# A change to a kernel

A Trainium2 kernel in Tile for eight cores. Each change is traced through the code before it is run; then its result is given, and at the end why.

## The inputs

From the reference program:

~~~python
D_MODEL = 1024
BATCH = 1
SEQ = 1024
DEPTH = 1
SSD_D_INNER = 1024
SSD_HEAD_DIM = 64
SSD_HEADS = SSD_D_INNER // SSD_HEAD_DIM
SSD_GROUPS = 2
SSD_D_STATE = 128
SSD_CONV = 4
SSD_CHUNK = 128
SSD_CONV_DIM = SSD_D_INNER + 2 * SSD_GROUPS * SSD_D_STATE
SSD_NORM_EPS = 1e-5
DA_HEADS = 8
DA_HEAD_DIM = 64
DA_WIDTH = DA_HEADS * 2 * DA_HEAD_DIM
ROPE_THETA = 500000.0
ROPE_DIM = DA_HEAD_DIM // 4
Q_BLOCK = 128
SUBLN_EPS = 1e-5
D_FF = 2816
FFN_CONV = 3
N_BRANCH = 2
NORM_EPS = 1e-6
IN_SPLITS = (
    SSD_D_INNER,
    SSD_D_INNER + SSD_CONV_DIM,
    SSD_D_INNER + SSD_CONV_DIM + SSD_HEADS,
    SSD_D_INNER + SSD_CONV_DIM + SSD_HEADS + DA_WIDTH,
    SSD_D_INNER + SSD_CONV_DIM + SSD_HEADS + 2 * DA_WIDTH,
    SSD_D_INNER + SSD_CONV_DIM + SSD_HEADS + 3 * DA_WIDTH,
)
IN_WIDTH = SSD_D_INNER + SSD_CONV_DIM + SSD_HEADS + 3 * DA_WIDTH + N_BRANCH * D_MODEL
kernel_name = 'hybrid_ssd_diffattn_gated_convffn'
~~~

The reference program's inputs, by name, type and shape, before any split over the cores:

~~~text
x: bfloat16 [1, 1024, 1024]
c: bfloat16 [1, 1024]
w_ada: bfloat16 [1, 1024, 6144]
b_ada: bfloat16 [1, 6144]
pre_norm1_w: bfloat16 [1, 1024]
w_in: bfloat16 [1, 1024, 7696]
conv_ssd_w: bfloat16 [1, 4, 1536]
conv_ssd_b: bfloat16 [1, 1536]
dt_bias: bfloat16 [1, 16]
a_log: bfloat16 [1, 16]
d_skip: bfloat16 [1, 16]
ssd_norm_w: bfloat16 [1, 1024]
w_ssd_o: bfloat16 [1, 1024, 1024]
lambda_q1: bfloat16 [1, 64]
lambda_k1: bfloat16 [1, 64]
lambda_q2: bfloat16 [1, 64]
lambda_k2: bfloat16 [1, 64]
subln_w: bfloat16 [1, 128]
w_attn_o: bfloat16 [1, 1024, 1024]
w_out: bfloat16 [1, 1024, 1024]
post_norm1_w: bfloat16 [1, 1024]
pre_norm2_w: bfloat16 [1, 1024]
w_up: bfloat16 [1, 1024, 5632]
conv_ffn_w: bfloat16 [1, 3, 5632]
conv_ffn_b: bfloat16 [1, 5632]
w_down: bfloat16 [1, 2816, 1024]
post_norm2_w: bfloat16 [1, 1024]
~~~

## The kernel

This version passes the check below.

~~~python
import numpy as np
import ml_dtypes
import concourse.bass as bass
import concourse.tile as tile
from concourse import mybir
AF = mybir.ActivationFunctionType
ALU = mybir.AluOpType
BF = mybir.dt.bfloat16
F32 = mybir.dt.float32
AX = mybir.AxisListType.X
ALL = [list(range(8))]
NEG = -1.0e30
def input_shard_spec():
    return {}
def _const_bf():
    p = np.arange(128)
    ident = np.eye(128)
    u = (p[:, None] <= p[None, :]).astype(np.float32)
    sl = (p[:, None] > p[None, :]).astype(np.float32)
    mq = np.where(p[None, :] > p[:, None], NEG, 0.0)
    mk = np.where(p[:, None] > p[None, :], NEG, 0.0)
    ones = np.ones((128, 128))
    return np.concatenate([ident, u, sl, mq, mk, ones], axis=1).astype(ml_dtypes.bfloat16)
def _const_q():
    p = np.zeros((128, 128))
    for s in range(2):
        for j in range(8):
            p[64 * s + 8 + j, 64 * s + j] = -1.0
            p[64 * s + j, 64 * s + 8 + j] = 1.0
    pos = np.arange(1024, dtype=np.float32)
    inv = np.power(np.float32(500000.0), -np.arange(0, 16, 2, dtype=np.float32) / np.float32(16.0)).astype(np.float32)
    ang = (inv[:, None] * pos[None, :]).astype(np.float32)
    co, si = np.ones((128, 1024)), np.zeros((128, 1024))
    for s in range(2):
        for j in range(2):
            co[64 * s + 8 * j:64 * s + 8 * j + 8] = np.cos(ang)
            si[64 * s + 8 * j:64 * s + 8 * j + 8] = np.sin(ang)
    return np.concatenate([p, co, si], axis=1).astype(ml_dtypes.bfloat16)
def kernel(tc, ins, outs):
    nc = tc.nc
    V, S, G, T, Y = nc.vector, nc.scalar, nc.gpsimd, nc.tensor, nc.sync
    out = outs[0]
    pid = nc.partition_id()
    def dep(inst, on):
        tc.add_manual_dep(
            inst.ins, on.ins.name,
            mybir.DependencyInfo(mybir.DependencyClass.Sync, mybir.DependencyReason.DATA),
            reason="stream")
    chain = []
    def stream(out_ap, in_ap, depth=3):
        i = Y.dma_start(out=out_ap, in_=in_ap)
        if len(chain) >= depth:
            dep(i, chain[-depth])
        chain.append(i)
        return i
    with tc.sbuf_pool(name="c", bufs=1) as cp, tc.sbuf_pool(name="w", bufs=1) as wp, \
            tc.sbuf_pool(name="t", bufs=2) as tp, tc.psum_pool(name="ps", bufs=3) as pp:
        def ps(shape, dt=F32, name="ps"):
            return pp.tile(shape, dt, tag="ps", name=name, bufs=3)
        def ps2(name="S"):
            return pp.tile([128, 1024], F32, tag="S", name=name, bufs=2)
        TAGS = {"qb": ("pT", 4), "qr": ("pT", 4), "b512": ("pT", 4), "jk5": ("jk", 2)}
        def tt(shape, dt, name, bufs=2):
            tag, bufs = TAGS.get(name, (name, bufs))
            return tp.tile(shape, dt, tag=tag, name=name, bufs=bufs)
        R2 = 54 * 1024
        PR = R2
        P2 = PR + 32 * 1024
        HR = P2 + 40 * 1024
        def at(shape, dt, name, off):
            return wp.tile(shape, dt, name=name, offset=off)
        ada1 = at([128, 8, 256], BF, "ada1", 0)
        xt = [at([128, 1024], BF, f"xt{i}", 4096 + 2048 * i) for i in range(8)]
        wbc = at([128, 8, 512], BF, "wbc", 20480)
        wqkv = at([128, 8, 386], BF, "wqkv", 28672)
        wxs = at([128, 8, 128], BF, "wxs", 34880)
        wz = at([128, 8, 128], BF, "wz", 36928)
        wg = at([128, 8, 256], BF, "wg", 38976)
        ada2 = at([128, 8, 512], BF, "ada2", 46 * 1024)
        wso = at([128, 8, 1024], BF, "wso", PR)
        wao = at([128, 8, 1024], BF, "wao", PR + 16384)
        wout = at([128, 8, 1024], BF, "wout", 36 * 1024)
        slots = [4096 * i for i in range(9)] + [P2 + 4096 * i for i in range(10)] + [PR + 4096 * i for i in range(8)]
        slots += [36 * 1024 + 4096 * i for i in range(4)] + [0, 4096]
        wup = [at([128, 8, 256], BF, f"wup{i}", slots[i]) for i in range(22)]
        wdn = [at([128, 2, 1024], BF, f"wdn{i}", slots[22 + i]) for i in range(11)]
        og = at([128, 8, 1024], BF, "og", 16384)
        hTo = at([128, 8, 131], BF, "hTo", 43072)
        dgx = [at([128, 128], BF, f"dg{i}", 45184 + 256 * i) for i in range(7)] + [cp.tile([128, 128], BF, name="dg7")]
        gsend = at([128, 8, 2, 128], BF, "gsend", HR + 16448)
        fT = at([128, 22, 128], BF, "fT", HR + 16448)
        xr = at([128, 1027], BF, "xr", P2)
        xc = at([128, 1024], F32, "xc", P2 + 2080)
        xth = at([128, 1024], BF, "xth", P2 + 6176)
        bsend = at([128, 8, 3, 128], BF, "bsend", P2 + 8224)
        bcx = at([128, 4, 128], F32, "bcx", P2 + 14368)
        dec = at([128, 2, 8, 128], BF, "dec", P2)
        cbm = at([128, 8, 128], BF, "cbm", P2 + 4096)
        pvb = at([128, 8, 128], BF, "pvb", P2 + 6144)
        xdt = at([128, 16, 64], BF, "xdt", P2 + 8192)
        xde = at([128, 16, 64], BF, "xde", P2 + 10240)
        lax = at([128, 8, 2, 64], BF, "lax", P2 + 12288)
        eaT = at([128, 1024], BF, "eaT", P2 + 14336)
        B0 = P2 + 16416
        kT = at([128, 1024], BF, "kT", B0)
        qT = at([128, 1024], BF, "qT", B0 + 2048)
        cq = at([128, 2048], BF, "cq", B0 + 4096)
        va = at([128, 8, 128], BF, "va", B0 + 8192)
        brecv = at([128, 8, 3, 128], BF, "brecv", B0 + 10272)
        sz = at([128, 1024], BF, "sz", B0 + 16416)
        xsT = at([128, 1024], BF, "xsT", B0 + 18464)
        ysend = at([128, 8, 128], BF, "ysend", B0 + 20512)
        hT = at([128, 8, 1027], BF, "hT", HR)
        x1 = at([128, 1024], F32, "x1", HR)
        yn = at([128, 8, 128], BF, "yn", HR + 4096)
        ms_ = at([128, 8, 128], BF, "ms_", HR + 6144)
        mT = at([128, 8, 128], BF, "mT", HR + 8192)
        x1b = at([128, 1024], BF, "x1b", HR + 10240)
        hT2 = at([128, 8, 130], BF, "hT2", HR + 12288)
        x2 = at([128, 1024], BF, "x2", HR + 14368)
        w_ada = ins["w_ada"][0]
        w_in = ins["w_in"][0]
        w_up = ins["w_up"][0]
        xd_ = ins["x"][0]
        def kp(ap):
            return ap.rearrange("(k p) n -> p k n", p=128)
        def r128(v):
            return v.rearrange("(k p) -> k p", p=128)
        t1 = cp.tile([106, 128], BF, name="t1")
        S.dma_start(out=t1[0:8, :], in_=r128(ins["c"][0]))
        xo = cp.tile([128, 1024], BF, name="xo")
        stream(xo[:], xd_[bass.ds(pid * 128, 128), :])
        cb = cp.tile([128, 768], BF, name="cb")
        S.dma_start(out=cb[:], in_=nc.inline_tensor(_const_bf(), name="cbf")[:, :])
        IDN, U, SL, MQ, MK, ONE = [cb[:, 128 * i:128 * i + 128] for i in range(6)]
        S.dma_start(out=t1[16:24, :], in_=r128(ins["pre_norm2_w"][0]))
        S.dma_start(out=t1[8:16, :], in_=r128(ins["pre_norm1_w"][0]))
        S.dma_start(out=t1[24:72, :], in_=r128(ins["b_ada"][0]))
        stream(ada1[:], kp(w_ada[:, bass.ds(pid * 256, 256)]))
        for i in range(8):
            stream(xt[i][:], xd_[128 * i:128 * i + 128, :], 4)
        for j, o in enumerate((2576, 3600)):
            stream(wqkv[:, :, 128 * j:128 * j + 128], kp(w_in[:, bass.ds(pid * 128 + o, 128)]))
        pq_ = cp.tile([128, 128], BF, name="pq_")
        cqd = nc.inline_tensor(_const_q(), name="cqd")
        Y.dma_start(out=pq_[:], in_=cqd[:, 0:128])
        stream(cq[:], cqd[:, 128:2176])
        stream(wqkv[:, :, 256:384], kp(w_in[:, bass.ds(pid * 128 + 4624, 128)]))
        stream(wqkv[:, :, 384:386], kp(w_in[:, bass.ds(pid * 2 + 2560, 2)]))
        stream(wbc[:], kp(w_in[:, 2048:2560]))
        stream(wxs[:], kp(w_in[:, bass.ds(pid * 128 + 1024, 128)]))
        stream(ada2[:], kp(w_ada[:, bass.ds(pid * 512 + 2048, 512)]))
        stream(wz[:], kp(w_in[:, bass.ds(pid * 128, 128)]))
        for j, o in enumerate((5648, 6672)):
            stream(wg[:, :, 128 * j:128 * j + 128], kp(w_in[:, bass.ds(pid * 128 + o, 128)]))
        def ld(w, n, depth=2):
            for q in range(4):
                stream(w[:, 2 * q:2 * q + 2, :], kp(ins[n][0][256 * q:256 * q + 256, :]), depth)
        def ld_up(i, depth=2):
            o = 256 * (i // 2) + 2816 * (i % 2)
            stream(wup[i][:], kp(w_up[:, o:o + 256]), depth)
        def ld_dn(i):
            stream(wdn[i][:], kp(ins["w_down"][0][256 * i:256 * i + 256, :]))
        ld(wso, "w_ssd_o")
        ld(wao, "w_attn_o")
        nhalf = cp.tile([128, 8], F32, name="nhalf")
        V.memset(nhalf[:], -0.5)
        def rsqrt(dst, src, scale, eps, name):
            n = src.shape[-1]
            tmp = tt([128, n], F32, "rs" + name)
            V.tensor_scalar(tmp[:], src, scale, eps, ALU.mult, ALU.add)
            G.tensor_tensor(dst, tmp[:], nhalf[:, 0:n], ALU.pow)
        pc = ps([128, 8], BF)
        T.transpose(pc[:], t1[0:8, :], IDN[0:8, 0:8])
        ct = cp.tile([128, 8], F32, name="ct")
        V.tensor_copy(ct[:], pc[:])
        cth = cp.tile([128, 8], F32, name="cth")
        S.activation(cth[:], ct[:], AF.Tanh, scale=0.5)
        csl = cp.tile([128, 8], BF, name="csl")
        V.scalar_tensor_tensor(csl[:], cth[:], 1.0, ct[:], ALU.add, ALU.mult)
        def modvec(wt, nb, name, extra=None):
            nt = nb + (extra is not None)
            ms = cp.tile([128, nt], F32, name="ms" + name)
            if extra is not None:
                extra(ms[:, nb:nt])
            pm = ps([128, nb])
            for j in range(nb):
                for k in range(8):
                    T.matmul(pm[:, j:j + 1], lhsT=wt[:, k, 128 * j:128 * j + 128], rhs=csl[:, k:k + 1], start=k == 0, stop=k == 7)
            V.tensor_scalar(ms[:, 0:nb], pm[:], 0.5, None, ALU.mult)
            mg = cp.tile([128, 8, nt], F32, name="mg" + name)
            with tc.collective(replica_groups=ALL, shared_outs=[mg[:]], sems=1) as cc:
                inc = cc.remote_dma_broadcast_einops(mg[:], ms[:], remote_sem=cc.sems[0], repeat="R p f -> S p R f")
                cc.wait_inc(cc.sems[0], inc, acquire=[mg[:]])
            return mg
        def own_scale(dst):
            ssx = cp.tile([128, 1], F32, name="ssx")
            jk = tt([128, 1024], BF, "jk")
            S.activation(jk[:], xo[:], AF.Square, accum_out=ssx[:])
            rsqrt(dst, ssx[:], 1.0 / 1024, 1e-6, "x")
        m1 = modvec(ada1, 2, "1", own_scale)
        pt0 = ps([128, 72], BF)
        T.transpose(pt0[:], t1[0:72, :], IDN[0:72, 0:72])
        PT0 = cp.tile([128, 72], F32, name="PT0")
        V.tensor_copy(PT0[:], pt0[:])
        wu = ps([128, 512])
        for _ in range(12):
            T.matmul(wu[:], lhsT=IDN, rhs=cb[:, 0:512], start=True, stop=True)
        V.memset(hT[:, :, 0:3], 0.0)
        sh1 = cp.tile([128, 8], F32, name="sh1")
        A1 = cp.tile([128, 8], F32, name="A1")
        for j in range(4):
            first_dg = V.tensor_scalar(dgx[j][:], IDN, m1[:, j, 2:3], None, ALU.mult)
        V.tensor_tensor(sh1[:].rearrange("p (r j) -> p r j", j=2), m1[:, 0:4, 0:2], PT0[:, 24:32].rearrange("p (r j) -> p r j", j=2), ALU.add)
        V.tensor_tensor(A1[:].rearrange("p (r j) -> p r j", j=2), m1[:, 4:8, 0:2], PT0[:, 32:40].rearrange("p (r j) -> p r j", j=2), ALU.add)
        V.scalar_tensor_tensor(A1[:], A1[:], 1.0, PT0[:, 8:16], ALU.add, ALU.mult)
        for j in range(4, 8):
            V.tensor_scalar(dgx[j][:], IDN, m1[:, j, 2:3], None, ALU.mult)
        for g in range(2):
            for k in range(8):
                if k % 4 == 0:
                    big = ps2()
                px = big[:, 512 * (k % 2):512 * (k % 2) + 512] if k % 4 < 2 else ps([128, 512])
                for i in range(4):
                    T.matmul(px[:, 128 * i:128 * i + 128], lhsT=xt[4 * g + i][:, 128 * k:128 * k + 128], rhs=dgx[4 * g + i][:], start=True, stop=True)
                dst = hT[:, k, 3 + 512 * g:3 + 512 * g + 512]
                if k % 2 == 0:
                    S.activation(dst, px[:, 0:512], AF.Identity, bias=sh1[:, k:k + 1], scale=A1[:, k:k + 1])
                else:
                    V.tensor_scalar(dst, px[:, 0:512], A1[:, k:k + 1], sh1[:, k:k + 1], ALU.mult, ALU.add)
        def rows(dst, src):
            dep(G.dma_start(out=dst, in_=src), first_dg)
        rows(t1[72:76, :], r128(ins["conv_ssd_b"][0, 1024:1536]))
        for j in range(4):
            rows(t1[76 + 4 * j:80 + 4 * j, :], r128(ins["conv_ssd_w"][0, j, 1024:1536]))
        rows(t1[92:93, :], ins["conv_ssd_b"][:, bass.ds(pid * 128, 128)])
        rows(t1[93:97, :], ins["conv_ssd_w"][0, :, bass.ds(pid * 128, 128)])
        rows(t1[97:105, :], r128(ins["ssd_norm_w"][0]))
        rows(t1[105:106, :], ins["subln_w"][:, :])
        lamv = cp.tile([128, 4, 64], BF, name="lamv")
        for j, n in enumerate(("lambda_q1", "lambda_k1", "lambda_q2", "lambda_k2")):
            rows(lamv[:, j, :], ins[n][0, :].partition_broadcast(128))
        dtv = cp.tile([128, 2, 2], BF, name="dtv")
        rows(dtv[:, 0, :], ins["dt_bias"][0, bass.ds(pid * 2, 2)].partition_broadcast(128))
        rows(dtv[:, 1, :], ins["a_log"][0, bass.ds(pid * 2, 2)].partition_broadcast(128))
        dsk = cp.tile([128, 1], BF, name="dsk")
        for h in range(2):
            rows(dsk[64 * h:64 * h + 64, :], ins["d_skip"][0, bass.ds(pid * 2 + h, 1)].partition_broadcast(64))
        pn_w = cp.tile([16, 128], BF, name="pn_w")
        rows(pn_w[0:8, :], r128(ins["post_norm1_w"][0]))
        rows(pn_w[8:16, :], r128(ins["post_norm2_w"][0]))
        t2 = cp.tile([88, 128], BF, name="t2")
        t3 = cp.tile([88, 128], BF, name="t3")
        for j in range(2):
            rows(t2[44 * j:44 * j + 44, :], r128(ins["conv_ffn_w"][0, j]))
        rows(t3[0:44, :], r128(ins["conv_ffn_w"][0, 2]))
        rows(t3[44:88, :], r128(ins["conv_ffn_b"][0]))
        pt = ps([128, 106], BF)
        T.transpose(pt[:], t1[:], IDN[0:106, 0:106])
        PT1 = cp.tile([128, 106], F32, name="PT1")
        V.tensor_copy(PT1[:], pt[:])
        hw = cp.tile([128, 25], F32, name="hw")
        V.tensor_scalar(hw[:], PT1[:, 72:97], 0.5, None, ALU.mult)
        def qk_proj(j, g):
            p_ = ps2()
            for k in range(8):
                T.matmul(p_[:, 0:512], lhsT=wqkv[:, k, 128 * j:128 * j + 128], rhs=hT[:, k, 3 + 512 * g:515 + 512 * g], start=k == 0, stop=k == 7)
            qb = tt([128, 512], BF, "qb")
            S.activation(qb[:], p_[:, 0:512], AF.Copy, scale=0.125 if j == 0 else 1.0)
            return qb
        def qk_rot(j, g, qb):
            dst = (qT, kT)[j]
            sl_ = slice(512 * g, 512 * g + 512)
            p2_ = ps([128, 512])
            T.matmul(p2_[:], lhsT=pq_[:], rhs=qb[:], start=True, stop=True)
            qr = tt([128, 512], BF, "qr")
            V.tensor_tensor(qr[:], p2_[:], cq[:, 1024 + 512 * g:1536 + 512 * g], ALU.mult)
            V.tensor_tensor(dst[:, sl_], qb[:], cq[:, sl_], ALU.mult)
            V.tensor_tensor(dst[:, sl_], dst[:, sl_], qr[:], ALU.add)
        dtr = cp.tile([128, 8, 2], F32, name="dtr")
        def v_tiles(i0, n):
            p_ = ps([128, 3, 130])
            for i in range(n):
                for k in range(8):
                    t0 = 3 + 128 * (i0 + i)
                    T.matmul(p_[:, i, :], lhsT=hT[:, k, t0:t0 + 128], rhs=wqkv[:, k, 256:386], start=k == 0, stop=k == 7)
            S.copy(va[:, i0:i0 + n, :], p_[:, 0:n, 0:128])
            V.tensor_copy(dtr[:, i0:i0 + n, :], p_[:, 0:n, 128:130])
        V.memset(xr[:, 0:3], 0.0)
        def xs_half(g):
            px = ps([128, 512])
            for k in range(8):
                T.matmul(px[:], lhsT=wxs[:, k, :], rhs=hT[:, k, 3 + 512 * g:515 + 512 * g], start=k == 0, stop=k == 7)
            S.copy(xr[:, 3 + 512 * g:515 + 512 * g], px[:])
            S.activation(xc[:, 512 * g:512 * g + 512], px[:], AF.Identity, bias=hw[:, 20:21], scale=hw[:, 24:25])
        def a2a(dst, src):
            with tc.collective(replica_groups=ALL, shared_outs=[dst], sems=1) as cc:
                inc = cc.remote_dma_broadcast_einops(dst, src, remote_sem=cc.sems[0], rearrange="R p S f -> S p R f")
                cc.wait_inc(cc.sems[0], inc, acquire=[dst])
        q0 = qk_proj(0, 0)
        k0 = qk_proj(1, 0)
        qk_rot(0, 0, q0)
        q1 = qk_proj(0, 1)
        qk_rot(1, 0, k0)
        k1 = qk_proj(1, 1)
        qk_rot(0, 1, q1)
        v_tiles(0, 3)
        qk_rot(1, 1, k1)
        V.tensor_copy(hTo[:], hT[:, :, bass.ds(pid * 128, 131)])
        for b2 in range(2):
            pb = ps([128, 2, 131])
            for j in range(2):
                b = 2 * b2 + j
                for k in range(8):
                    T.matmul(pb[:, j, :], lhsT=wbc[:, k, 128 * b:128 * b + 128], rhs=hTo[:, k, :], start=k == 0, stop=k == 7)
            for j in range(2):
                b = 2 * b2 + j
                S.activation(bcx[:, b, :], pb[:, j, 3:131], AF.Identity, bias=hw[:, b:b + 1], scale=hw[:, 16 + b:17 + b])
                for tap in range(3):
                    V.scalar_tensor_tensor(bcx[:, b, :], pb[:, j, tap:tap + 128], hw[:, 4 + 4 * tap + b:5 + 4 * tap + b], bcx[:, b, :], ALU.mult, ALU.add)
        bct = cp.tile([128, 4, 128], BF, name="bct")
        S.activation(bct[:], bcx[:], AF.Tanh)
        bcs = cp.tile([128, 4, 128], BF, name="bcs")
        V.scalar_tensor_tensor(bcs[:].rearrange("p a b -> p (a b)"), bct[:].rearrange("p a b -> p (a b)"), 1.0, bcx[:].rearrange("p a b -> p (a b)"), ALU.add, ALU.mult)
        pbt = ps([128, 2, 128], BF)
        for g in range(2):
            T.transpose(pbt[:, g, :], bcs[:, g, :], IDN)
        for g in range(2):
            for j in range(2):
                V.tensor_copy(bsend[:, 4 * g:4 * g + 4, j, :], bcs[:, g + 2 * j, :].unsqueeze(1).to_broadcast([128, 4, 128]))
            S.copy(bsend[:, 4 * g:4 * g + 4, 2, :], pbt[:, g, :].unsqueeze(1).to_broadcast([128, 4, 128]))
        a2a(brecv[:].rearrange("p r a b -> p r (a b)"), bsend[:].rearrange("p r a b -> p r (a b)"))
        xs_half(0)
        v_tiles(3, 3)
        v_tiles(6, 2)
        xs_half(1)
        m2_ = modvec(ada2, 4, "2")
        for i in range(9):
            ld_up(i)
        lj = cp.tile([128, 64], F32, name="lj")
        ls = cp.tile([128, 2], F32, name="ls")
        for j in range(2):
            V.scalar_tensor_tensor(lj[:], lamv[:, 2 * j, :], 1.0, lamv[:, 2 * j + 1, :], ALU.mult, ALU.mult, accum_out=ls[:, j:j + 1])
        le = cp.tile([128, 2], F32, name="le")
        S.activation(le[:], ls[:], AF.Exp)
        lamc = cp.tile([128, 2], F32, name="lamc")
        V.memset(lamc[:, 0:1], 1.0)
        V.scalar_tensor_tensor(lamc[:, 1:2], le[:, 1:2], -0.2, le[:, 0:1], ALU.add, ALU.subtract)
        av = cp.tile([128, 2], F32, name="av")
        S.activation(av[:], dtv[:, 1, :], AF.Exp)
        sub8 = cp.tile([128, 1], F32, name="sub8")
        V.tensor_scalar(sub8[:], PT1[:, 105:106], 0.8, None, ALU.mult)
        asend = cp.tile([128, 8, 128], BF, name="asend")
        att = {}
        def sA(i):
            cols = 128 * (i + 1)
            pS = [ps2(), ps2()]
            for lo in range(0, cols, 512):
                hi = min(cols, lo + 512)
                for s in range(2):
                    T.matmul(pS[s][:, lo:hi], lhsT=qT[64 * s:64 * s + 64, 128 * i:128 * i + 128], rhs=kT[64 * s:64 * s + 64, lo:hi], start=True, stop=hi != cols)
            for s in range(2):
                T.matmul(pS[s][:, cols - 128:cols], lhsT=IDN, rhs=MQ, start=False, stop=True)
            nm = tt([128, 2], F32, "nm")
            sm = tt([128, 2], F32, "sm")
            pr = [tt([128, 1024], BF, "P", 4) for _ in range(2)]
            for s in range(2):
                V.reduce_max(nm[:, s:s + 1], pS[s][:, 0:cols], axis=AX, negate=True)
                S.activation(pr[s][:, 0:cols], pS[s][:, 0:cols], AF.Exp, bias=nm[:, s:s + 1], accum_out=sm[:, s:s + 1])
            rc = tt([128, 2], F32, "rc")
            V.reciprocal(rc[:], sm[:])
            V.tensor_tensor(rc[:], rc[:], lamc[:], ALU.mult)
            dg = tt([128, 2, 128], BF, "dga")
            for s in range(2):
                V.tensor_scalar(dg[:, s, :], IDN, rc[:, s:s + 1], None, ALU.mult)
            att[i] = (pr, dg)
        def sC(i):
            pr, dg = att[i]
            if i % 4 == 3:
                att["o"] = pp.tile([128, 4, 128], F32, tag="o", name="po", bufs=1)
            po = att["o"]
            pbs = []
            for b0 in range(0, i + 1, 4):
                nb = min(4, i + 1 - b0)
                pt_ = ps([128, 4, 128])
                for j in range(b0, b0 + nb):
                    for s in range(2):
                        T.matmul(pt_[:, j - b0, :], lhsT=pr[s][:, 128 * j:128 * j + 128], rhs=dg[:, s, :], start=s == 0, stop=s == 1)
                pb_ = tt([128, 4, 128], BF, "pT", 4)
                if b0:
                    V.tensor_copy(pb_[:, 0:nb, :], pt_[:, 0:nb, :])
                else:
                    S.copy(pb_[:, 0:nb, :], pt_[:, 0:nb, :])
                pbs.append((b0, nb, pb_))
            for b0, nb, pb_ in pbs:
                for j in range(b0, b0 + nb):
                    T.matmul(po[:, i % 4, :], lhsT=pb_[:, j - b0, :], rhs=va[:, j, :], start=j == 0, stop=j == i)
            att[i] = po
            oq = tt([128, 128], BF, "oq")
            so = tt([128, 1], F32, "so")
            S.activation(oq[:], po[:, i % 4, :], AF.Square, accum_out=so[:])
            ro = tt([128, 1], F32, "ro")
            rsqrt(ro[:], so[:], 1.0 / 128, 1e-5, "o")
            obb = tt([128, 128], BF, "obb")
            V.tensor_scalar(obb[:], po[:, i % 4, :], ro[:], None, ALU.mult)
            att[i] = obb
        def sD(i):
            pt2 = ps([128, 128], BF)
            T.transpose(pt2[:], att[i][:], IDN)
            V.tensor_scalar(asend[:, i, :], pt2[:], sub8[:], None, ALU.mult)
        dt = cp.tile([128, 8, 2], F32, name="dt")
        la = cp.tile([128, 8, 2], F32, name="la")
        de = cp.tile([128, 2, 8, 2], F32, name="de")
        pv = [cp.tile([128, 128], F32, name=f"pv{j}") for j in range(2)]
        dD = cp.tile([128, 128], BF, name="dD")
        dskf = cp.tile([128, 1], F32, name="dskf")
        yrecv = cp.tile([128, 8, 128], BF, name="yrecv")
        grecv = cp.tile([128, 8, 2, 128], BF, name="grecv")
        GB = cp.tile([128, 2, 1024], BF, name="GB")
        CF = cp.tile([128, 4, 44], F32, name="CF")
        A2 = cp.tile([128, 8], F32, name="A2")
        mod2 = cp.tile([128, 32], F32, name="mod2")
        sh2 = mod2[:, 8:16]
        def f_dt():
            dtb = dtv[:, 0, :].unsqueeze(1).to_broadcast([128, 8, 2])
            V.tensor_tensor(dt[:], dtr[:], dtb, ALU.add)
            S.activation(dt[:], dt[:], AF.Softplus)
            V.scalar_tensor_tensor(la[:], dt[:], -1.0, av[:].unsqueeze(1).to_broadcast([128, 8, 2]), ALU.mult, ALU.mult)
            lab = cp.tile([128, 8, 2], BF, name="lab")
            V.tensor_copy(lab[:], la[:])
            pd = ps([128, 32])
            labf = lab[:].rearrange("p c h -> p (c h)")
            T.matmul(pd[:, 0:16], lhsT=SL, rhs=labf, start=True, stop=True)
            T.matmul(pd[:, 16:32], lhsT=ONE, rhs=labf, start=True, stop=True)
            S.activation(de[:].rearrange("p a c h -> p (a c h)"), pd[:], AF.Exp)
            att["lab"] = lab
        def f_conv():
            for tap in range(3):
                V.scalar_tensor_tensor(xc[:], xr[:, tap:tap + 1024], hw[:, 21 + tap:22 + tap], xc[:], ALU.mult, ALU.add)
            S.activation(xth[:], xc[:], AF.Tanh)
            V.scalar_tensor_tensor(xsT[:], xth[:], 1.0, xc[:], ALU.add, ALU.mult)
            V.tensor_copy(dskf[:], dsk[:])
            V.tensor_scalar(dD[:], IDN, dskf[:], None, ALU.mult)
        def f_z(g):
            pz = ps([128, 512])
            for k in range(8):
                T.matmul(pz[:], lhsT=wz[:, k, :], rhs=hT[:, k, 3 + 512 * g:515 + 512 * g], start=k == 0, stop=k == 7)
            zt = tt([128, 512], F32, "f512", 3)
            S.activation(zt[:], pz[:], AF.Tanh, scale=0.5)
            V.scalar_tensor_tensor(sz[:, 512 * g:512 * g + 512], zt[:], 1.0, pz[:], ALU.add, ALU.mult)
        def f_ea():
            V.tensor_copy(lax[:], att["lab"][:].unsqueeze(3).to_broadcast([128, 8, 2, 64]))
            for g in range(2):
                pe = ps([128, 512])
                for c in range(4):
                    T.matmul(pe[:, 128 * c:128 * c + 128], lhsT=lax[:, 4 * g + c].rearrange("p h d -> p (h d)"), rhs=U, start=True, stop=True)
                S.activation(eaT[:, 512 * g:512 * g + 512], pe[:], AF.Exp)
        def f_dec(h):
            for g in range(2):
                pe = ps([128, 4, 128])
                for c in range(4):
                    am = tt([128, 128], BF, "am", 4)
                    G.tensor_scalar(am[:], SL, la[:, 4 * g + c, h:h + 1], None, ALU.mult)
                    T.matmul(pe[:, c, :], lhsT=am[:], rhs=U, start=True, stop=True)
                S.activation(dec[:, h, 4 * g:4 * g + 4, :], pe[:], AF.Exp)
        def f_xt():
            pxt = ps([128, 8, 128], BF)
            for c in range(8):
                T.transpose(pxt[:, c, :], xsT[:, 128 * c:128 * c + 128], IDN)
            V.tensor_tensor(xdt[:], pxt[:].rearrange("p c (h d) -> p (c h) d", h=2), dt[:].rearrange("p c h -> p (c h)").unsqueeze(2).to_broadcast([128, 16, 64]), ALU.mult)
            V.tensor_tensor(xde[:], xdt[:], de[:, 0].rearrange("p c h -> p (c h)").unsqueeze(2).to_broadcast([128, 16, 64]), ALU.mult)
        def f_cb():
            for g in range(2):
                pcb = ps([128, 4, 128])
                for c in range(4):
                    T.matmul(pcb[:, c, :], lhsT=brecv[:, 4 * g + c, 0, :], rhs=brecv[:, 4 * g + c, 1, :], start=True, stop=True)
                V.tensor_tensor(cbm[:, 4 * g:4 * g + 4, :], pcb[:], U.unsqueeze(1).to_broadcast([128, 4, 128]), ALU.mult)
        def f_wt():
            for h in range(2):
                V.tensor_tensor(dec[:, h], cbm[:], dec[:, h], ALU.mult)
        def f_state():
            V.memset(pvb[:, 0, :], 0.0)
            for g in range(2):
                pst = ps([128, 4, 128])
                for c in range(4):
                    cc_ = 4 * g + c
                    if cc_ == 7:
                        continue
                    T.matmul(pst[:, c, :], lhsT=brecv[:, cc_, 2, :], rhs=xde[:, 2 * cc_:2 * cc_ + 2, :].rearrange("p h d -> p (h d)"), start=True, stop=True)
                for c in range(4):
                    cc_ = 4 * g + c
                    if cc_ == 7:
                        continue
                    new, old = pv[(cc_ + 1) % 2], pv[cc_ % 2]
                    if cc_ == 0:
                        V.tensor_copy(new[:], pst[:, c, :])
                    else:
                        for h in range(2):
                            V.scalar_tensor_tensor(new[:, 64 * h:64 * h + 64], old[:, 64 * h:64 * h + 64], de[:, 1, cc_, h:h + 1], pst[:, c, 64 * h:64 * h + 64], ALU.mult, ALU.add)
                    G.tensor_copy(pvb[:, cc_ + 1, :], new[:])
        def f_y(g):
            p1 = ps([128, 512])
            p2 = ps([128, 512])
            T.matmul(p1[:], lhsT=dD[:], rhs=xsT[:, 512 * g:512 * g + 512], start=True, stop=False)
            for c in range(4):
                cc_ = 4 * g + c
                for h in range(2):
                    T.matmul(p1[64 * h:64 * h + 64, 128 * c:128 * c + 128], lhsT=xdt[:, 2 * cc_ + h, :], rhs=dec[:, h, cc_, :], start=False, stop=c == 3)
                T.matmul(p2[:, 128 * c:128 * c + 128], lhsT=pvb[:, cc_, :], rhs=brecv[:, cc_, 1, :], start=True, stop=True)
            ya = tt([128, 512], F32, "f512", 3)
            V.tensor_tensor(ya[:], p2[:], eaT[:, 512 * g:512 * g + 512], ALU.mult)
            V.tensor_tensor(ya[:], ya[:], p1[:], ALU.add)
            V.scalar_tensor_tensor(ysend[:, 4 * g:4 * g + 4, :].rearrange("p a b -> p (a b)"), ya[:], 0.5, sz[:, 512 * g:512 * g + 512], ALU.mult, ALU.mult)
            if g == 1:
                a2a(yrecv[:], ysend[:])
        def f_gate(a, g):
            pg = ps([128, 512])
            for k in range(8):
                T.matmul(pg[:], lhsT=wg[:, k, 128 * a:128 * a + 128], rhs=hT[:, k, 3 + 512 * g:515 + 512 * g], start=k == 0, stop=k == 7)
            S.activation(gsend[:, 4 * g:4 * g + 4, a, :], pg[:].rearrange("p (r t) -> p r t", r=4), AF.Tanh, scale=0.5)
            if a == 1 and g == 1:
                a2a(grecv[:].rearrange("p r a t -> p r (a t)"), gsend[:].rearrange("p r a t -> p r (a t)"))
                V.tensor_scalar(grecv[:], grecv[:], 0.5, 0.5, ALU.mult, ALU.add)
        def f_gb():
            m2 = m2_[:].rearrange("p r j -> p (r j)")
            V.tensor_tensor(mod2[:], m2, PT1[:, 40:72], ALU.add)
            V.scalar_tensor_tensor(A2[:], mod2[:, 16:24], 1.0, PT1[:, 16:24], ALU.add, ALU.mult)
            ppn = ps([128, 16], BF)
            T.transpose(ppn[:], pn_w[:], IDN[0:16, 0:16])
            g12 = cp.tile([128, 16], BF, name="g12")
            V.scalar_tensor_tensor(g12[:, 0:8], mod2[:, 0:8], 32.0, ppn[:, 0:8], ALU.mult, ALU.mult)
            V.scalar_tensor_tensor(g12[:, 8:16], mod2[:, 24:32], 32.0, ppn[:, 8:16], ALU.mult, ALU.mult)
            pgr = ps([16, 128], BF)
            T.transpose(pgr[:], g12[:], IDN)
            gr = cp.tile([16, 128], BF, name="gr")
            V.tensor_copy(gr[:], pgr[:])
            for a in range(2):
                for hf in range(2):
                    pgb = ps([128, 512])
                    for c in range(4):
                        j = 8 * a + 4 * hf + c
                        T.matmul(pgb[:, 128 * c:128 * c + 128], lhsT=IDN[0:16, j:j + 1].to_broadcast([16, 128]), rhs=gr[:], start=True, stop=True)
                    S.copy(GB[:, a, 512 * hf:512 * hf + 512], pgb[:])
            for j, t_ in enumerate((t2, t3)):
                pcf = ps([128, 88], BF)
                T.transpose(pcf[:], t_[:], IDN[0:88, 0:88])
                V.tensor_copy(CF[:, 2 * j:2 * j + 2, :].rearrange("p a b -> p (a b)"), pcf[:])
        def f_yn():
            y2 = tt([128, 8, 128], BF, "jk")
            V.tensor_tensor(y2[:], yrecv[:], yrecv[:], ALU.mult)
            pss = ps([128, 2])
            for g in range(2):
                for r in range(4):
                    T.matmul(pss[:, g:g + 1], lhsT=y2[:, 4 * g + r, :], rhs=ONE[:, 0:1], start=r == 0, stop=r == 3)
            yrs = tt([128, 2], F32, "yrs")
            rsqrt(yrs[:], pss[:], 1.0 / 512, 1e-5, "y")
            dgy = tt([128, 2, 128], BF, "dga")
            py = ps([128, 2, 128])
            for g in range(2):
                V.tensor_scalar(dgy[:, g, :], IDN, yrs[:, g:g + 1], None, ALU.mult)
                T.matmul(py[:, g, :], lhsT=ONE, rhs=dgy[:, g, :], start=True, stop=True)
            for r in range(8):
                V.scalar_tensor_tensor(yn[:, r, :], yrecv[:, r, :], PT1[:, 97 + r:98 + r], py[:, r // 4, :], ALU.mult, ALU.mult)
        def f_so(hf):
            pz = ps([128, 4, 128])
            for c in range(4):
                for r in range(8):
                    T.matmul(pz[:, c, :], lhsT=wso[:, r, 512 * hf + 128 * c:512 * hf + 128 * c + 128], rhs=yn[:, r, :], start=r == 0, stop=r == 7)
            V.tensor_tensor(ms_[:, 4 * hf:4 * hf + 4, :], pz[:], grecv[:, 4 * hf:4 * hf + 4, 0, :], ALU.mult)
        def f_early():
            for i in range(9, 13):
                ld_up(i)
        def f_wout():
            ld(wout, "w_out")
        fill = [
            lambda: f_z(0), f_ea, lambda: f_z(1), lambda: f_dec(0), lambda: f_gate(0, 0), lambda: f_dec(1),
            f_xt, lambda: f_gate(0, 1), f_cb, lambda: f_gate(1, 0), f_wt, f_state, lambda: f_gate(1, 1), f_wout,
            lambda: f_y(0), lambda: f_y(1), f_early, f_gb, f_yn, lambda: f_so(0), lambda: f_so(1)]
        n_fill = [0]
        def more(n):
            for _ in range(n):
                if n_fill[0] < len(fill):
                    fill[n_fill[0]]()
                    n_fill[0] += 1
        E_ = mybir.EngineType
        with tc.manual_schedule(engines={E_.PE, E_.Activation, E_.DVE}):
            f_dt()
            f_conv()
            order = list(range(7, -1, -1))
            for x_, i in enumerate(order):
                sA(i)
                more(1)
                if x_ >= 2:
                    sD(order[x_ - 2])
                if x_ >= 1:
                    sC(order[x_ - 1])
                more(1)
            sD(1)
            sC(0)
            sD(0)
        arecv = cp.tile([128, 8, 128], BF, name="arecv")
        a2a(arecv[:], asend[:])
        more(len(fill))
        pm = ps2()
        first = None
        for hf in range(2):
            p_a = ps([128, 4, 128])
            for c in range(4):
                for r in range(8):
                    i = T.matmul(p_a[:, c, :], lhsT=wao[:, r, 512 * hf + 128 * c:512 * hf + 128 * c + 128], rhs=arecv[:, r, :], start=r == 0, stop=r == 7)
                    first = first or i
            mb = tt([128, 4, 128], BF, "b512")
            gsl = slice(4 * hf, 4 * hf + 4)
            V.tensor_tensor(mb[:], p_a[:], grecv[:, gsl, 1, :], ALU.mult)
            V.tensor_tensor(mT[:, gsl, :], mb[:], ms_[:, gsl, :], ALU.add)
            for r in range(4 * hf, 4 * hf + 4):
                for h2 in range(2):
                    T.matmul(pm[:, 512 * h2:512 * h2 + 512], lhsT=mT[:, r, :], rhs=wout[:, r, 512 * h2:512 * h2 + 512], start=r == 0, stop=r == 7)
        for i in range(13, 19):
            ld_up(i, 3)
            if i == 13:
                dep(chain[-1], first)
        for i in range(19, 22):
            ld_up(i, 3)
        for i in range(9):
            ld_dn(i)
        def row_rsqrt(halves, name):
            st = tt([128, 2], F32, "st" + name)
            for hf in range(2):
                jk = tt([128, 512], BF, "jk5")
                S.activation(jk[:], halves[hf], AF.Square, accum_out=st[:, hf:hf + 1])
            sm = tt([128, 1], F32, "sm" + name)
            V.tensor_scalar(sm[:], st[:, 0:1], st[:, 1:2], 1024e-6, ALU.add, ALU.add)
            r = tt([128, 1], F32, "r" + name)
            G.tensor_tensor(r[:], sm[:], nhalf[:, 0:1], ALU.pow)
            return r
        rm = row_rsqrt([pm[:, 0:512], pm[:, 512:1024]], "m")
        xas = []
        for hf in range(2):
            xa = tt([128, 512], F32, "f512", 3)
            V.tensor_tensor(xa[:], pm[:, 512 * hf:512 * hf + 512], GB[:, 0, 512 * hf:512 * hf + 512], ALU.mult)
            xas.append(xa)
        for hf in range(2):
            sl_ = slice(512 * hf, 512 * hf + 512)
            V.scalar_tensor_tensor(x1b[:, sl_], xas[hf][:], rm[:], xo[:, sl_], ALU.mult, ALU.add)
        st2 = tt([128, 2], F32, "sth")
        for hf in range(2):
            jk = tt([128, 512], BF, "jk5")
            S.activation(jk[:], x1b[:, 512 * hf:512 * hf + 512], AF.Square, accum_out=st2[:, hf:hf + 1])
        sm2 = tt([128, 1], F32, "smh")
        V.tensor_scalar(sm2[:], st2[:, 0:1], st2[:, 1:2], 1024e-6, ALU.add, ALU.add)
        r2 = tt([128, 1], F32, "rh")
        G.tensor_tensor(r2[:], sm2[:], nhalf[:, 0:1], ALU.pow)
        dg2 = cp.tile([128, 128], BF, name="dg2")
        V.tensor_scalar(dg2[:], IDN, r2[:], 32.0, ALU.mult, ALU.mult)
        for hf in range(2):
            ph = ps([128, 4, 128])
            for c in range(4):
                k = 4 * hf + c
                T.matmul(ph[:, c, :], lhsT=x1b[:, 128 * k:128 * k + 128], rhs=dg2[:], start=True, stop=True)
            for c in range(4):
                k = 4 * hf + c
                if c % 2 == 0:
                    S.activation(hT2[:, k, 2:130], ph[:, c, :], AF.Identity, bias=sh2[:, k:k + 1], scale=A2[:, k:k + 1])
                else:
                    V.tensor_scalar(hT2[:, k, 2:130], ph[:, c, :], A2[:, k:k + 1], sh2[:, k:k + 1], ALU.mult, ALU.add)
        for hf in range(2):
            sl_ = slice(512 * hf, 512 * hf + 512)
            V.scalar_tensor_tensor(x1[:, sl_], xas[hf][:], rm[:], xo[:, sl_], ALU.mult, ALU.add)
        hs = cp.tile([128, 8, 2], BF, name="hs")
        V.tensor_copy(hs[:], hT2[:, :, 128:130])
        hal = cp.tile([128, 9, 16], BF, name="hal")
        V.memset(hal[:, 0, :], 0.0)
        hsf = hs[:].rearrange("p k t -> p (k t)")
        with tc.collective(replica_groups=ALL, shared_outs=[hal[:, 1:9, :]], sems=1) as cc:
            inc = cc.remote_dma_broadcast_einops(hal[:, 1:9, :], hsf, remote_sem=cc.sems[0], repeat="R p f -> S p R f")
            cc.wait_inc(cc.sems[0], inc, acquire=[hal[:, 1:9, :]])
        pdn = ps2()
        pus = {}
        def up(b):
            pu = pus[b] = ps([128, 2, 130])
            for a in range(2):
                wt = wup[2 * (b // 2) + a]
                for k in range(8):
                    T.matmul(pu[:, a, 2:130], lhsT=wt[:, k, 128 * (b % 2):128 * (b % 2) + 128], rhs=hT2[:, k, 2:130], start=k == 0, stop=k == 7)
        def up_halo(b):
            pu = pus[b]
            for a in range(2):
                wt = wup[2 * (b // 2) + a]
                for k in range(8):
                    T.matmul(pu[:, a, 0:2], lhsT=wt[:, k, 128 * (b % 2):128 * (b % 2) + 128], rhs=hT2[:, k, 0:2], start=k == 0, stop=k == 7)
        def up_all(b):
            pu = pus[b] = ps([128, 2, 130])
            for a in range(2):
                wt = wup[2 * (b // 2) + a]
                for k in range(8):
                    T.matmul(pu[:, a, :], lhsT=wt[:, k, 128 * (b % 2):128 * (b % 2) + 128], rhs=hT2[:, k, :], start=k == 0, stop=k == 7)
        def conv(b):
            pu = pus[b]
            cv = tt([128, 2, 128], F32, "cv", 3)
            for a in range(2):
                n = 22 * a + b
                S.activation(cv[:, a, :], pu[:, a, 2:130], AF.Identity, bias=CF[:, 3, n:n + 1], scale=CF[:, 2, n:n + 1])
                V.scalar_tensor_tensor(cv[:, a, :], pu[:, a, 1:129], CF[:, 1, n:n + 1], cv[:, a, :], ALU.mult, ALU.add)
                V.scalar_tensor_tensor(cv[:, a, :], pu[:, a, 0:128], CF[:, 0, n:n + 1], cv[:, a, :], ALU.mult, ALU.add)
            ge = tt([128, 128], F32, "ge", 3)
            S.activation(ge[:], cv[:, 0, :], AF.Gelu_apprx_tanh)
            G.tensor_tensor(fT[:, b, :], ge[:], cv[:, 1, :], ALU.mult)
        def down(b):
            for hf in range(2):
                T.matmul(pdn[:, 512 * hf:512 * hf + 512], lhsT=fT[:, b, :], rhs=wdn[b // 2][:, b % 2, 512 * hf:512 * hf + 512], start=b == 0, stop=b == 21)
        for b in range(3):
            up(b)
        V.tensor_copy(hT2[:, :, 0:2], hal[:, bass.ds(pid, 1), :].rearrange("p o (k t) -> p (o k) t", k=8))
        for b in range(3):
            up_halo(b)
            conv(b)
        ld_dn(9)
        ld_dn(10)
        for b in range(3, 22):
            up_all(b)
            conv(b)
            down(b - 3)
        for b in range(19, 22):
            down(b)
        rf = row_rsqrt([pdn[:, 0:512], pdn[:, 512:1024]], "f")
        xas = []
        for hf in range(2):
            xa = tt([128, 512], F32, "f512", 3)
            V.tensor_tensor(xa[:], pdn[:, 512 * hf:512 * hf + 512], GB[:, 1, 512 * hf:512 * hf + 512], ALU.mult)
            xas.append(xa)
        for hf in range(2):
            sl_ = slice(512 * hf, 512 * hf + 512)
            V.scalar_tensor_tensor(x2[:, sl_], xas[hf][:], rf[:], x1[:, sl_], ALU.mult, ALU.add)
        with tc.collective(replica_groups=ALL, shared_outs=[og[:]], sems=1) as cc:
            inc = cc.remote_dma_broadcast_einops(og[:], x2[:], remote_sem=cc.sems[0], repeat="R p f -> S p R f")
            cc.wait_inc(cc.sems[0], inc, acquire=[og[:]])
        Y.dma_start(out=out[0].rearrange("(r p) f -> p r f", p=128), in_=og[:])
~~~

## The check

Each version is built for the chip and then run in the instruction-level simulator with its race detector on. The run must end, and the outputs must be finite and agree with the reference within bounds. A version can fail by a data race, a semaphore race, a deadlock, NaN or inf, wrong values, a read of memory that it has not written, or a refusal by the build. The simulator fills memory that was never written with NaN and refuses most reads of bytes that still belong to an earlier tile. Tile gives a tile its slot at its first write; tiles of one tag take their slots in the order in which the code first writes them, while other ready work may be reordered; a deadlock over slots is found when the kernel is built.

## Change 1, to the kernel above

~~~diff
--- before.py
+++ after.py
@@ -97,9 +97,9 @@
         dec = at([128, 2, 8, 128], BF, "dec", P2)
         cbm = at([128, 8, 128], BF, "cbm", P2 + 4096)
         pvb = at([128, 8, 128], BF, "pvb", P2 + 6144)
+        laU = at([128, 8, 2, 128], BF, "laU", P2 + 8224)
         xdt = at([128, 16, 64], BF, "xdt", P2 + 8192)
         xde = at([128, 16, 64], BF, "xde", P2 + 10240)
-        lax = at([128, 8, 2, 64], BF, "lax", P2 + 12288)
         eaT = at([128, 1024], BF, "eaT", P2 + 14336)
         B0 = P2 + 16416
         kT = at([128, 1024], BF, "kT", B0)
@@ -352,7 +352,7 @@
         V.tensor_scalar(sub8[:], PT1[:, 105:106], 0.8, None, ALU.mult)
         asend = cp.tile([128, 8, 128], BF, name="asend")
         att = {}
-        def sA(i):
+        def a1(i):
             cols = 128 * (i + 1)
             pS = [ps2(), ps2()]
             for lo in range(0, cols, 512):
@@ -362,23 +362,29 @@
             for s in range(2):
                 T.matmul(pS[s][:, cols - 128:cols], lhsT=IDN, rhs=MQ, start=False, stop=True)
             nm = tt([128, 2], F32, "nm")
+            att["S", i] = (pS, nm)
+        def a2max(i, s):
+            pS, nm = att["S", i]
+            V.reduce_max(nm[:, s:s + 1], pS[s][:, 0:128 * (i + 1)], axis=AX, negate=True)
+        def a2exp(i):
+            pS, nm = att["S", i]
+            cols = 128 * (i + 1)
             sm = tt([128, 2], F32, "sm")
             pr = [tt([128, 1024], BF, "P", 4) for _ in range(2)]
             for s in range(2):
-                V.reduce_max(nm[:, s:s + 1], pS[s][:, 0:cols], axis=AX, negate=True)
                 S.activation(pr[s][:, 0:cols], pS[s][:, 0:cols], AF.Exp, bias=nm[:, s:s + 1], accum_out=sm[:, s:s + 1])
+            att["P", i] = (pr, sm)
+        def a3(i):
+            pr, sm = att["P", i]
             rc = tt([128, 2], F32, "rc")
             V.reciprocal(rc[:], sm[:])
             V.tensor_tensor(rc[:], rc[:], lamc[:], ALU.mult)
             dg = tt([128, 2, 128], BF, "dga")
             for s in range(2):
                 V.tensor_scalar(dg[:, s, :], IDN, rc[:, s:s + 1], None, ALU.mult)
-            att[i] = (pr, dg)
-        def sC(i):
-            pr, dg = att[i]
-            if i % 4 == 3:
-                att["o"] = pp.tile([128, 4, 128], F32, tag="o", name="po", bufs=1)
-            po = att["o"]
+            att["P", i] = (pr, dg)
+        def c1(i):
+            pr, dg = att["P", i]
             pbs = []
             for b0 in range(0, i + 1, 4):
                 nb = min(4, i + 1 - b0)
@@ -387,27 +393,33 @@
                     for s in range(2):
                         T.matmul(pt_[:, j - b0, :], lhsT=pr[s][:, 128 * j:128 * j + 128], rhs=dg[:, s, :], start=s == 0, stop=s == 1)
                 pb_ = tt([128, 4, 128], BF, "pT", 4)
-                if b0:
-                    V.tensor_copy(pb_[:, 0:nb, :], pt_[:, 0:nb, :])
-                else:
-                    S.copy(pb_[:, 0:nb, :], pt_[:, 0:nb, :])
+                S.copy(pb_[:, 0:nb, :], pt_[:, 0:nb, :])
                 pbs.append((b0, nb, pb_))
-            for b0, nb, pb_ in pbs:
+            att["T", i] = pbs
+        def c2(i):
+            if i % 4 == 3:
+                att["o"] = pp.tile([128, 4, 128], F32, tag="o", name="po", bufs=1)
+            po = att["o"]
+            for b0, nb, pb_ in att["T", i]:
                 for j in range(b0, b0 + nb):
                     T.matmul(po[:, i % 4, :], lhsT=pb_[:, j - b0, :], rhs=va[:, j, :], start=j == 0, stop=j == i)
-            att[i] = po
             oq = tt([128, 128], BF, "oq")
             so = tt([128, 1], F32, "so")
             S.activation(oq[:], po[:, i % 4, :], AF.Square, accum_out=so[:])
+            att["O", i] = (po, so)
+        def c3(i):
+            po, so = att["O", i]
             ro = tt([128, 1], F32, "ro")
             rsqrt(ro[:], so[:], 1.0 / 128, 1e-5, "o")
+            att["R", i] = ro
+        def c4(i):
             obb = tt([128, 128], BF, "obb")
-            V.tensor_scalar(obb[:], po[:, i % 4, :], ro[:], None, ALU.mult)
-            att[i] = obb
-        def sD(i):
+            V.tensor_scalar(obb[:], att["O", i][0][:, i % 4, :], att["R", i][:], None, ALU.mult)
+            att["B", i] = obb
+        def d1(i):
             pt2 = ps([128, 128], BF)
-            T.transpose(pt2[:], att[i][:], IDN)
-            V.tensor_scalar(asend[:, i, :], pt2[:], sub8[:], None, ALU.mult)
+            T.transpose(pt2[:], att["B", i][:], IDN)
+            S.activation(asend[:, i, :], pt2[:], AF.Copy, scale=sub8[:])
         dt = cp.tile([128, 8, 2], F32, name="dt")
         la = cp.tile([128, 8, 2], F32, name="la")
         de = cp.tile([128, 2, 8, 2], F32, name="de")
@@ -421,22 +433,25 @@
         A2 = cp.tile([128, 8], F32, name="A2")
         mod2 = cp.tile([128, 32], F32, name="mod2")
         sh2 = mod2[:, 8:16]
-        def f_dt():
+        def f_dt1():
             dtb = dtv[:, 0, :].unsqueeze(1).to_broadcast([128, 8, 2])
             V.tensor_tensor(dt[:], dtr[:], dtb, ALU.add)
             S.activation(dt[:], dt[:], AF.Softplus)
+        def f_conv():
+            for tap in range(3):
+                V.scalar_tensor_tensor(xc[:], xr[:, tap:tap + 1024], hw[:, 21 + tap:22 + tap], xc[:], ALU.mult, ALU.add)
+        lab = cp.tile([128, 8, 2], BF, name="lab")
+        def f_dt2():
             V.scalar_tensor_tensor(la[:], dt[:], -1.0, av[:].unsqueeze(1).to_broadcast([128, 8, 2]), ALU.mult, ALU.mult)
-            lab = cp.tile([128, 8, 2], BF, name="lab")
             V.tensor_copy(lab[:], la[:])
+            V.tensor_tensor(laU[:], U.unsqueeze(1).unsqueeze(1).to_broadcast([128, 8, 2, 128]), lab[:].unsqueeze(3).to_broadcast([128, 8, 2, 128]), ALU.mult)
+        def f_pd():
             pd = ps([128, 32])
             labf = lab[:].rearrange("p c h -> p (c h)")
             T.matmul(pd[:, 0:16], lhsT=SL, rhs=labf, start=True, stop=True)
             T.matmul(pd[:, 16:32], lhsT=ONE, rhs=labf, start=True, stop=True)
             S.activation(de[:].rearrange("p a c h -> p (a c h)"), pd[:], AF.Exp)
-            att["lab"] = lab
-        def f_conv():
-            for tap in range(3):
-                V.scalar_tensor_tensor(xc[:], xr[:, tap:tap + 1024], hw[:, 21 + tap:22 + tap], xc[:], ALU.mult, ALU.add)
+        def f_xs2():
             S.activation(xth[:], xc[:], AF.Tanh)
             V.scalar_tensor_tensor(xsT[:], xth[:], 1.0, xc[:], ALU.add, ALU.mult)
             V.tensor_copy(dskf[:], dsk[:])
@@ -449,19 +464,15 @@
             S.activation(zt[:], pz[:], AF.Tanh, scale=0.5)
             V.scalar_tensor_tensor(sz[:, 512 * g:512 * g + 512], zt[:], 1.0, pz[:], ALU.add, ALU.mult)
         def f_ea():
-            V.tensor_copy(lax[:], att["lab"][:].unsqueeze(3).to_broadcast([128, 8, 2, 64]))
             for g in range(2):
-                pe = ps([128, 512])
-                for c in range(4):
-                    T.matmul(pe[:, 128 * c:128 * c + 128], lhsT=lax[:, 4 * g + c].rearrange("p h d -> p (h d)"), rhs=U, start=True, stop=True)
-                S.activation(eaT[:, 512 * g:512 * g + 512], pe[:], AF.Exp)
+                pe = ps([128, 4, 128])
+                for h in range(2):
+                    T.matmul(pe[64 * h:64 * h + 64, :, :], lhsT=ONE[:, 0:64], rhs=laU[:, 4 * g:4 * g + 4, h, :], start=True, stop=True)
+                S.activation(eaT[:, 512 * g:512 * g + 512].rearrange("p (c t) -> p c t", c=4), pe[:], AF.Exp)
         def f_dec(h):
             for g in range(2):
                 pe = ps([128, 4, 128])
-                for c in range(4):
-                    am = tt([128, 128], BF, "am", 4)
-                    G.tensor_scalar(am[:], SL, la[:, 4 * g + c, h:h + 1], None, ALU.mult)
-                    T.matmul(pe[:, c, :], lhsT=am[:], rhs=U, start=True, stop=True)
+                T.matmul(pe[:], lhsT=SL, rhs=laU[:, 4 * g:4 * g + 4, h, :], start=True, stop=True)
                 S.activation(dec[:, h, 4 * g:4 * g + 4, :], pe[:], AF.Exp)
         def f_xt():
             pxt = ps([128, 8, 128], BF)
@@ -572,35 +583,48 @@
                 ld_up(i)
         def f_wout():
             ld(wout, "w_out")
-        fill = [
-            lambda: f_z(0), f_ea, lambda: f_z(1), lambda: f_dec(0), lambda: f_gate(0, 0), lambda: f_dec(1),
-            f_xt, lambda: f_gate(0, 1), f_cb, lambda: f_gate(1, 0), f_wt, f_state, lambda: f_gate(1, 1), f_wout,
-            lambda: f_y(0), lambda: f_y(1), f_early, f_gb, f_yn, lambda: f_so(0), lambda: f_so(1)]
-        n_fill = [0]
-        def more(n):
-            for _ in range(n):
-                if n_fill[0] < len(fill):
-                    fill[n_fill[0]]()
-                    n_fill[0] += 1
+        order = list(range(7, -1, -1))
+        fx = [[lambda: f_z(0)], [f_pd, f_ea, lambda: f_dec(0)], [lambda: f_dec(1), f_xt], [f_cb], [f_wt, f_state],
+              [lambda: f_y(0)], [lambda: f_y(1)], [f_early]]
+        fy = [[lambda: f_z(1)], [lambda: f_gate(0, 0)], [lambda: f_gate(0, 1)], [lambda: f_gate(1, 0)], [lambda: f_gate(1, 1), f_wout],
+              [f_gb], [], []]
         E_ = mybir.EngineType
         with tc.manual_schedule(engines={E_.PE, E_.Activation, E_.DVE}):
-            f_dt()
+            f_dt1()
             f_conv()
-            order = list(range(7, -1, -1))
-            for x_, i in enumerate(order):
-                sA(i)
-                more(1)
-                if x_ >= 2:
-                    sD(order[x_ - 2])
-                if x_ >= 1:
-                    sC(order[x_ - 1])
-                more(1)
-            sD(1)
-            sC(0)
-            sD(0)
+            f_dt2()
+            f_xs2()
+            for t_ in range(10):
+                cur = order[t_] if t_ < 8 else None
+                p1_ = order[t_ - 1] if 1 <= t_ < 9 else None
+                p2_ = order[t_ - 2] if t_ >= 2 else None
+                if cur is not None:
+                    a1(cur)
+                if p2_ is not None:
+                    c4(p2_)
+                    d1(p2_)
+                if p1_ is not None:
+                    c1(p1_)
+                if cur is not None:
+                    a2max(cur, 0)
+                    a2max(cur, 1)
+                    a2exp(cur)
+                    for f in fx[t_]:
+                        f()
+                if p1_ is not None:
+                    c2(p1_)
+                if cur is not None:
+                    a3(cur)
+                if p1_ is not None:
+                    c3(p1_)
+                if cur is not None:
+                    for f in fy[t_]:
+                        f()
         arecv = cp.tile([128, 8, 128], BF, name="arecv")
         a2a(arecv[:], asend[:])
-        more(len(fill))
+        f_yn()
+        f_so(0)
+        f_so(1)
         pm = ps2()
         first = None
         for hf in range(2):
~~~

### Trace

1. The hunks in order:
 - `lax` (2048 bytes at P2+12288) goes and `laU` ([128,8,2,128] BF) comes at P2+8224.
 - `sA` becomes `a1`, `a2max`, `a2exp`, `a3` (tags S, nm, sm, P, rc, dga).
 - `sC` becomes `c1` to `c4` (tags ps, pT, o, oq, so, ro, rso, obb), and all `pT` copies move to ScalarE.
 - `sD` becomes `d1`, whose scaling moves to ScalarE.
 - `f_dt` and `f_conv` split into `f_dt1`, `f_conv`, `f_dt2`, `f_pd`, `f_xs2`; `lab` is created outside.
 - `f_ea` and `f_dec` read `laU`; the `am` tag goes.
 - The `fill` list becomes `fx` and `fy` with a ten-trip loop; `f_early` and `f_gb` move inside the manual schedule, while `f_yn` and `f_so` stay after it.

2. Bytes of `laU`: 8·2·128·2 = 4096, so P2+8224 to P2+12320. `xth` is P2+6176 plus 2048 and ends at exactly 8224: no overlap. `bsend` (8224 to 14368), `xdt` (8192 to 10240) and `xde` (10240 to 12288) overlap it. `eaT` starts at 14336, clear of it.

3. Can `xdt` or `xde` destroy `laU` while it is needed? `laU` is written in `f_dt2` before the loop. Its readers are `f_ea` and `f_dec(0)` in `fx[1]` and `f_dec(1)`, first in `fx[2]`. `f_xt`, which first writes `xdt`, is second in `fx[2]`. The release of `laU` depends on PE reads standing earlier in the fixed order, so the VectorE write waits on something that can finish. The last reader and the overwriter are neighbours, in the correct order.

4. Does `laU` land while `bsend` is still being sent? `bsend` is last read by the a2a into `brecv`, earlier in the code; `f_dt2` must wait for that release. Peers' sends need their own `bcs` work, which precedes this on every core. No cycle.

5. Other overlaps under the new order. `dec` (P2 to +4096) covers `xr` and part of `xc`, first written at trip 1; `f_conv` and `f_xs2` read `xr` and `xc` before the loop. `cbm` (4096 to 6144) at trip 3 lies over `xc`, done. `pvb` (6144 to 8192) at trip 4 lies over `xc` and `xth`, done. `wup9` to `wup12` are P2 to P2+16384, loaded at trip 7; the last readers of `dec`, `pvb`, `xdt` and `eaT` are in `f_y(1)` at trip 6. `kT` begins at P2+16416, untouched. `wout` (36 KiB to 52 KiB) covers `wz`, last read at trip 0, and `wg`, last read by `f_gate(1, 1)` just before `f_wout` in `fy[4]`. All are ordered.

6. Values of `f_ea`. Formerly row (h,d), column t was the sum over s of la[s]·U[s,t]. Now `lhsT=ONE[:, 0:64]` gives the sum of U[s,t]·lab[s], identical, and products with 0 or 1 are exact in bf16. The outputs `pe[64 * h:64 * h + 64, :, :]` are 512 fp32 columns, one bank, on quadrants 0-1 then 2-3. Does the second `start=True` clear the first? The Trainium skill's PSUM page limits the clear to the quadrants written, and nothing accumulates anyway.

7. Values of `f_dec`. Formerly lhsT was SL·la rounded to bf16, against U; now SL against U·lab. Both give the sum over m<s<=t of bf16(la[s]). One matmul with N = 4·128 = 512 fills one bank. The moving pattern steps 256 elements per c, with 128 contiguous.

8. The write of `laU`: both inputs are broadcasts to [128,8,2,128], with free steps (0,0,1) and (2,1,0). That is three free dims plus partitions. All operands start at partition 0 in SBUF, so they share a quadrant. `lab` is written just before on the same engine; Tile supplies that wait.

9. Producers before readers. `de` comes from `f_pd` at trip 1 and is read in `f_xt` at trip 2. `f_wt` (trip 4) follows `f_cb` (3) and both `f_dec`s. `f_y(0)` (5) needs `sz` from trip 0, `eaT` from 1, `pvb` from 4 and `dD` from before the loop. `f_gb` reads `m2_`, `pn_w`, `t2` and `t3`, all issued earlier. Every read is covered.

10. Loop ends: trip 0 has cur 7 only; trip 1 has cur 6, p1 7; trip 5 has cur 2, p1 3, p2 4; trip 8 has p1 0, p2 1; trip 9 has p2 0 only. `fx` and `fy` have eight entries and are indexed only when cur exists. All eight rows of `asend` are written before the a2a.

11. Could the single `o` bank jam? `c2(7)` creates it at trip 1 for rows 7 to 4. `c2(3)` at trip 5 needs a new one; the old one's last reader is `c4(4)`, run at trip 5 before `c2`. Its `ro` came from GpSimd at trip 4. Had `c4` followed `c2` this would hang; as written it frees. `att["O", 4]` keeps the old handle.

12. Other slots. S (2): `a1(cur)` needs both, freed by `a2exp` of the prior trip. ps (3): `c1` holds at most two, copied out by ScalarE ahead of the next phase; `f_y` holds two, `f_gb` no more than three. pT (4): at most two per trip, consumed by `c2` in the same trip. P (4): `c1(p1)` precedes the next `a2exp` pair. dga (2): written in `a3`, read in the next trip's `c1`. `so` and `ro` live at most one trip with two slots.

13. Within a trip, PE runs a1, d1, c1, fx, c2, fy; VectorE runs c4, maxima, fx, a3, c3, fy; ScalarE runs d1, copies, exps, fx, square, fy. d1 needs c4, whose `ro` is from the last trip; the maxima need a1; a3 needs a2exp. Each dependency points backwards in the listing, so the three orders have no cycle. At trip 4 VectorE meets the `grecv` scaling and waits for the collective, which needs `f_gate` work issued before it on all cores. The `ysend` a2a still comes second.

14. `po` is read by `c4(p2)` while PE later writes another column for p1: one bank, two engines. Both accesses are on the same tile, so Tile orders them; groups in it close one after another, so a later `start` clears no open sum.

15. `d1`: `AF.Copy` with `scale=sub8[:]`, a [128,1] F32 operand written before the loop. The Trainium skill's ScalarE page allows scale as a per-partition pointer and PSUM operands. The output is bf16 SBUF, the same product as before.

16. No fault stands. The riskiest new access is `laU` under `xdt`/`xde`, closed by `f_dec(1)` preceding `f_xt` in `fx[2]`; next come the `o` bank, closed by `c4(p2_)` preceding `c2(p1_)`, and the builder's acceptance of a pointer scale on Copy. The forecast is a pass.

Verdict before the run: it passes the check (chance of passing: 84 in 100).

### Result

The version passed the check.

## Why change 1 passed

A near version deadlocked:

~~~text
concourse.bass_interp.DeadlockException: Deadlock detected!
Tile S_812 (needed by I-814, InstMatmult from kernel.py::361) is waiting for a slot of tag 'S' (without tag= or offset=, a tile's tag is its name) of pool 'ps' (bufs=2); all of that tag's slots are held by S_766, S_767.
Tile xth_178 (needed by I-762, InstActivation from kernel.py::455) is waiting for a slot of tag 'offset=94240 bytes=2048 bufs=1 align_bytes=32' of pool 'w' (bufs=1); live tiles on the bytes of that tag's free slots: laU_184.
[cut]
~~~

From that version to this one:

~~~diff
--- before.py
+++ after.py
@@ -98,5 +98,5 @@
         cbm = at([128, 8, 128], BF, "cbm", P2 + 4096)
         pvb = at([128, 8, 128], BF, "pvb", P2 + 6144)
-        laU = at([128, 8, 2, 128], BF, "laU", P2 + 8192)
+        laU = at([128, 8, 2, 128], BF, "laU", P2 + 8224)
         xdt = at([128, 16, 64], BF, "xdt", P2 + 8192)
         xde = at([128, 16, 64], BF, "xde", P2 + 10240)
~~~

The easiest break was the start byte of `laU`. P2 is 88064. `xth` sits at P2+6176 = 94240 and takes 2048 bytes, so it ends at 96288 = P2+8224. `laU` starts exactly there.

The near version had `laU` at P2+8192, covering the last 32 bytes of `xth`. `f_dt2` writes `laU` before `f_xs2` first writes `xth`, so the Tanh into `xth` had to wait until `laU` was released. The message says this: `xth_178` waits on offset 94240, held by `laU_184`.

The release needs the matmuls in `f_ea` and `f_dec`, from trip 1 on. On PE these stand behind `a1(6)`, which needs S slots. `S_812` waits while `S_766` and `S_767` hold both, likely those of `a1(7)`. They come free only after `a2exp(7)`, which on ScalarE stands behind the blocked Tanh. Under `manual_schedule` neither engine can step past, so the ring closes. With `P2 + 8224` the Tanh needs nothing from `laU`.

`xdt` at P2+8192 also overlaps the end of `xth`, but it is first written in `f_xt`, after `xth` was read. The rule comes from the message: a first write waits while live tiles hold its bytes. The pass proves nothing about the chip beyond the simulator.

The trace in hindsight. The forecast was right. Step 2 decided it: `xth` "ends at exactly 8224: no overlap", and 6176 + 2048 = 8224 holds. It did not ask what a 32-byte overlap would have cost.

Step 11 is false in "Had `c4` followed `c2` this would hang". `c4(4)` on VectorE needs `ro` from trip 4 and the old `po`, nothing from `c2(3)`. Moved with `d1` to just after `c2`, it could still run and free the bank; a ring needs `c4(4)` behind `c3(3)`, whose `so` comes from `c2(3)`. This variant was not run.

The result settles the doubt over the pointer scale on `AF.Copy`: the build accepted it.

To carry over. When a tile is placed at a fixed offset and written earlier than a neighbour under a fixed engine order, add up both end bytes. A few shared bytes make the neighbour's first write wait for the new tile's last reader, which may stand behind that write.
